# A change to a kernel

A Trainium2 kernel in raw Bass. Each change is traced through the code before it is run; then its result is given, and at the end why.

## The inputs

From the reference program:

~~~python
D_MODEL = 1024
BATCH = 1
SEQ = 512
DEPTH = 1
N_MIXERS = 2
POOL_EXPAND = 2
D_POOL = POOL_EXPAND * D_MODEL
POOL_WINDOWS = (2, 4, 8, 16)
N_POOL_GROUPS = len(POOL_WINDOWS)
POOL_GROUP = D_POOL // N_POOL_GROUPS
HEAD_DIM = 64
N_HEADS = D_MODEL // HEAD_DIM
N_KV = 4
HPG = N_HEADS // N_KV
D_ATT = N_HEADS * HEAD_DIM
D_KV = N_KV * HEAD_DIM
N_BRANCH = 3
CMP_BLOCK = 32
CMP_STRIDE = 16
CMP_HIDDEN = 4 * HEAD_DIM
SEL_BLOCK = 64
SEL_TOPN = 8
WINDOW = 256
Q_BLOCK = 64
NSA_SPLITS = (D_ATT, D_KV, D_KV, D_KV, D_KV, D_KV, D_KV, D_ATT, N_BRANCH * N_HEADS)
NSA_VALUE_SLOTS = (2, 4, 6)
D_NSA_IN = sum(NSA_SPLITS)
N_POOL_LAYERS = (DEPTH + N_MIXERS - 1) // N_MIXERS
N_NSA_LAYERS = DEPTH // N_MIXERS
DN_ALPHA = (2.0 * DEPTH) ** 0.25
DN_BETA = (8.0 * DEPTH) ** -0.25
LN_EPS = 1e-5
NEG_INF = -1e30
FORCE_SCORE = 1e9
CHUNK = 64
MIX_WIDTH = D_MODEL
CONV_W = MIX_WIDTH // 2
LRU_W = MIX_WIDTH - CONV_W
N_CONV_HEADS = 8
N_LRU_HEADS = 8
CONV_HD = CONV_W // N_CONV_HEADS
def setup_inputs(seed=0):
    out = dict(first_inputs(seed))
    for name, value in second_inputs(seed + 1).items():
        if name != "x":
            out[name + "_2"] = value
    return out
def setup_inputs(seed=0):
    import zlib
    import numpy as np
    out = dict(_drawn_inputs(seed))
    spreads = {}
    factors = {'pool_scale': 8.0,
     'norm1_g_2': 5.534,
     'conv_b_b_2': 3.409,
     'b_r_2': 21.672,
     'b_i_2': 8.0,
     'gn_a_2': 52.439,
     'gn_b_2': 59.463,
     'norm2_g_2': 25.721,
     'final_g_2': 25.55}
    for name, (base, spread) in spreads.items():
        noise = np.random.default_rng([zlib.crc32(name.encode()), seed]).standard_normal(out[name].shape)
        drawn = base * np.exp(spread * noise) if base else spread * noise
        out[name] = __import__('jax').numpy.asarray(drawn.astype(out[name].dtype))
    for name, factor in factors.items():
        out[name] = (out[name] * factor).astype(out[name].dtype)
    return out
~~~

## The kernel

This version passes the check below. Parts that the changes do not touch are left out, as marked.

~~~python
import concourse.bass as bass
from concourse import mybir
from contextlib import ExitStack
P = 128
T = 512
NT = T // P
DM = 1024
KD = DM // P
WINDOWS = (2, 4, 8, 16)
NG = len(WINDOWS)
GC = 4
PAD = 16
NKP = NG * GC
# ... lines 14 to 20 stand in the diff
TOPK = 16
NKEYS = 128
DKH = 64
RING = 8
STEPS = NT * HEADS
# ... lines 26 to 31 left out
C_CONVA, C_CONVB = 24, 36
# ... lines 33 to 39 stand in the diff
            return ctx.enter_context(nc.sbuf_tensor(name, shape, dt))
        def sem(name):
            return ctx.enter_context(nc.semaphore(name))
        xres = sb("xres", [P, NT, DM])
        ada = sb("ada", [P, 6, DM])
        lnw = sb("lnw", [P, 2, DM])
# ... lines 46 to 48 left out
        pars = sb("pars", [P, NPAR])
        cact = sb("cact", [P, KD])
        invcnt = sb("invcnt", [P, PAD])
        stats = sb("stats", [P, 16])
# ... lines 53 to 103 stand in the diff
        topv = sb("topv", [P, 2, TOPK])
        topi = sb("topi", [P, 2, TOPK], u32)
        topf = sb("topf", [P, 2, TOPK])
# ... lines 107 to 109 left out
        abf = sb("abf", [P, TOPK, 2])
        iota16 = sb("iota16", [P, TOPK])
        top1 = sb("top1", [P, 1])
# ... lines 113 to 129 stand in the diff
        grp_mm = sem("grp_mm")
        yin_ready = sem("yin_ready")
        acc_ready = sem("acc_ready")
        acc_mm = sem("acc_mm")
# ... lines 134 to 144 stand in the diff
            sem, ("xr_copied", "gg_ready", "gc_copied", "sig_ready", "sq_ready"))
        cx_ready, yb_ready, ya_ready, yT_ready = map(sem, ("cx_ready", "yb_ready", "ya_ready", "yT_ready"))
# ... lines 147 to 151 left out
        y2_mm, y2_read, h2_ready, h2_tr, h2T_ready = map(
            sem, ("y2_mm", "y2_read", "h2_ready", "h2_tr", "h2T_ready"))
        q_mm, q_copied, score_mm, score_ready = map(sem, ("q_mm", "q_copied", "score_mm", "score_ready"))
# ... lines 155 to 158 left out
        cur_ready, best_ready, exp_ready, idx_ready = map(sem, ("cur_ready", "best_ready", "exp_ready", "idx_ready"))
        dots_done, gelu_done, diag_ready = map(sem, ("dots_done", "gelu_done", "diag_ready"))
# ... lines 161 to 163 left out
        def row_on_all(row):
# ... lines 165 to 174 stand in the diff
                sp.dma_start(adaring[:, b % ADA_RING, :, :].rearrange("p k f -> p (k f)"),
                             w_ada[b, :, :]).then_inc(ada_arr[b % ADA_RING], 16)
            def load_grp(g):
# ... lines 178 to 241 stand in the diff
                sp.wait_ge(out_ready, t + 1)
                sp.dma_start(out[bass.ds(t * P, P), :], outb).then_inc(out_stored, 16)
                sp.wait_ge(out_stored, 16 * t + 16)
                sp.sem_inc(outb_free, 1)
        @block.gpsimd
        def _(pool):
# ... lines 248 to 251 left out
            nc.gpsimd.iota(invcnt[:, :], pattern=[[1, PAD]], base=1, channel_multiplier=0,
                           allow_small_or_imprecise_dtypes=True).then_inc(consts, 1)
# ... lines 254 to 262 stand in the diff
                    pool.sem_inc(pool_go, 1)
                    for n in range(TOPK):
                        pool.wait_ge(slot_free, 2 * TOPK * i + TOPK * e + n + 1)
                        pool.sem_inc(pool_go, 1)
                        nc.gpsimd.indirect_dma_start(
                            ring[:, n % RING, :], None, experts,
                            bass.IndirectOffsetOnAxis(ap=idx[:, e, n:n + 1], axis=0)).then_inc(arr[n % RING], 16)
# ... lines 270 to 278 stand in the diff
                def ada_sum(i):
                    pe.wait_ge(acc_ready, ADA_PER_G * g + i + 1)
                    if i < GC:
                        pe.wait_ge(z_ready, GC * g + i + 1)
                    else:
                        pe.wait_ge(ada_added, ADA_PER_G * g + i - 1)
                    bank = GC + i if i < GC else GC + i - 2
# ... lines 286 to 301 stand in the diff
                        ada_sum(4)
                        ada_sum(5)
                pe.wait_ge(m_ready, GC * g + GC)
                pe.wait_ge(grp_arr, 16 * g + 16)
                for d in range(GC):
                    for c in range(GC):
                        last = mm(ps[d][:, :], lhsT=wgrp[:, c, d * P:(d + 1) * P], rhs=pooled[:, c, :],
                                  start=(c == 0), stop=(c == GC - 1))
# ... lines 310 to 323 stand in the diff
                    bank = ps[t] if k < 4 else ps[4 + t]
                    last = nc.tensor.transpose(bank[:, (k % 4) * P:(k % 4 + 1) * P],
                                               h1tmp[:, t % 2, k * P:(k + 1) * P], ident[:, :])
                last.then_inc(h1_tr, 1)
            def head_means(n):
                pe.wait_ge(sq_ready, n + 1)
                if n:
# ... lines 331 to 353 stand in the diff
                        mm(ps[5][:, :], lhsT=bdr[:, j, :], rhs=cx[:, 0:T], start=True, stop=True).then_inc(gates_mm, 1)
                        mm(ps[6][:, :], lhsT=bdi[:, j, :], rhs=cx[:, 0:T], start=True, stop=True).then_inc(gates_mm, 1)
            head_means(2 * NJ - 2)
            head_means(2 * NJ - 1)
            pe.wait_ge(yT_ready, 2 * NJ)
            pe.wait_ge(wout2_in, 16)
# ... lines 360 to 413 left out
            with pe.Fori(0, NT, 1) as t:
# ... lines 415 to 417 left out
                with pe.Fori(0, HEADS // 2, 1) as i:
                    for e in range(2):
                        for n in range(TOPK):
                            pe.wait_ge(diag_ready, t * (HEADS * TOPK) + i * (2 * TOPK) + TOPK * e + n + 1)
                            for half in range(2):
                                last = mm(ps[half][:, :], lhsT=diag[:, n % RING, :],
                                          rhs=ring[:, n % RING, DM + half * T:DM + (half + 1) * T],
                                          start=False, stop=False)
                            last.then_inc(slot_free, 1)
                for half in range(2):
                    last = mm(ps[half][:, :].rearrange("p (a b) -> p a b", a=4), lhsT=zeros, rhs=zero_rows, start=False, stop=True)
# ... lines 429 to 434 stand in the diff
            nc.scalar.activation(lscr[:, 0, :], lscr[:, 0, :], ACT.Exp, scale=-1.0).then_inc(lam_exp, 1)
            act.wait_ge(lam_one, 2)
            nc.scalar.activation(lscr[:, 0, :], lscr[:, 0, :], ACT.Ln).then_inc(lam_ln, 1)
# ... lines 438 to 452 stand in the diff
            for t in range(NT + 1):
                if t < NT:
                    root(13, 2 * t + 1)
                    root(14, 2 * t + 2)
# ... lines 457 to 464 stand in the diff
                act.wait_ge(norm_mm, n + 1)
# ... lines 466 to 484 stand in the diff
                                         bias=pars[:, bias + j:bias + j + 1]).then_inc(sig_ready, 1)
# ... lines 486 to 493 stand in the diff
                nc.scalar.activation(sqb[:, 0:T], gg[:, 0:T], ACT.Square).then_inc(sq_ready, 1)
# ... lines 495 to 502 left out
            def copy_h2T(t):
                act.wait_ge(h2_tr, t + 1)
                for b in range(2):
                    dst = lnw if b == 0 else ada
                    nc.scalar.copy(dst[:, 0:2, :].rearrange("p a (k f) -> p (a k) f", k=2)[:, :, t * P:(t + 1) * P],
# ... lines 508 to 515 stand in the diff
            act.wait_ge(h2_ready, NT)
            for h in range(HEADS + 1):
                if h < HEADS:
                    act.wait_ge(q_mm, h + 1)
# ... lines 520 to 527 stand in the diff
                copy_h2T(t)
            for h in range(HEADS + 1):
                if h < HEADS:
                    act.wait_ge(q_mm, HEADS + h + 1)
                    nc.scalar.copy(qT[:, h % 2, P:T], ps[2 + h % 2][:, 0:T - P]).then_inc(q_copied, 1)
# ... lines 533 to 536 left out
            with act.Fori(0, NT, 1) as t:
                with act.Fori(0, HEADS // 2, 1) as i:
# ... lines 539 to 545 stand in the diff
                                                 dots[:, e, BATCH * b:BATCH * (b + 1)], ACT.Gelu).then_inc(gelu_done, 1)
                            if b == 3:
                                act.wait_ge(best_ready, step + 2)
                                nc.scalar.activation(best[:, :], best[:, :], ACT.Exp,
                                                     accum_out=esum[:, :]).then_inc(exp_ready, 1)
                root(14, 3 * NT + 1 + t)
# ... lines 552 to 557 stand in the diff
            nc.vector.memset(headmean[:, :], 0.0)
# ... lines 559 to 576 left out
            tt(lrate[:, :], lscr[:, 0, :], lscr[:, 1, :], ALU.add)
# ... lines 578 to 584 stand in the diff
                    dve.wait_ge(acc_mm, b - 1)
                dst = adaacc[:, b % 2, :]
                for k in range(KD):
                    w = adaring[:, b % ADA_RING, k, :]
                    if k == 0:
                        last = ts(dst, w, cact[:, 0:1], None, ALU.mult)
                    else:
                        dve.drain()
                        last = stt(dst, w, cact[:, k:k + 1], dst, ALU.mult, ALU.add)
                last.then_inc(acc_ready, 1)
                dve.wait_ge(acc_ready, b + 1)
                dve.sem_inc(ada_used, 1)
            def ada_add(b):
                dve.wait_ge(acc_mm, b + 1)
                q, c = b // 4, (b % 4) * ADA_W
# ... lines 600 to 605 stand in the diff
                    dve.drain()
                    last = stt(dst, dst, 1.0, ntmp[:, c:c + ADA_W], ALU.add, ALU.mult)
                last.then_inc(ada_added, 1)
            def window(g, s):
                w = WINDOWS[g]
                dve.wait_ge(u_ready, GC * g + s + 1)
                src, shift = upad[:, s, :], 1
# ... lines 613 to 649 left out
            def rms_scale(src, junk, col, nth):
# ... lines 651 to 654 left out
                ts(stats[:, col:col + 1], stats[:, col:col + 1], 1.0 / DM, EPS, ALU.mult, ALU.add).then_inc(var_ready, 1)
# ... lines 656 to 665 stand in the diff
                    stt(row[:, c], row[:, c], ALPHA, ps[4 * half + t][:, :], ALU.mult, ALU.add)
                    dve.drain()
                    nc.vector.bn_stats(stats[:, 6 * half:6 * half + 6], row[:, c])
# ... lines 669 to 680 left out
                if t >= 2:
                    dve.wait_ge(h1_tr, t - 1)
                rms_scale(row, h1, 14, 2 * t + 2)
# ... lines 684 to 689 stand in the diff
            dve.sem_inc(pads2, 1)
            def par(col, j):
                return pars[:, col + j:col + j + 1]
# ... lines 693 to 699 left out
            for j in range(NJ):
# ... lines 701 to 721 left out
                dve.drain()
# ... lines 723 to 729 stand in the diff
                w = C_CONVA + 3 * j
                ca = ya[:, 0:T]
                ts(ca, vp[:, 0:T], pars[:, w:w + 1], None, ALU.mult)
# ... lines 733 to 738 left out
                nc.vector.tensor_tensor_scan(h, a, u, 0.0, ALU.mult, ALU.add)
# ... lines 740 to 746 stand in the diff
            for t in range(NT):
                dve.wait_ge(y2_mm, 2 * t + 2)
                row, hrow = xres[:, t, :], h2[:, t, :]
                dve.drain()
                for half in range(2):
                    c = slice(half * T, (half + 1) * T)
                    last = tt(xtmp[:, c], ps[2 * t + half][:, :], ada[:, 2, c], ALU.mult)
# ... lines 754 to 761 left out
            def choose(part, to):
# ... lines 763 to 794 left out
                if part == 4:
# ... lines 796 to 802 left out
                    nc.vector.tensor_copy(idx[:, to, :], idxf).then_inc(idx_ready, 1)
                if part == 5:
                    nc.vector.reciprocal(esum[:, :], esum[:, :])
# ... lines 806 to 817 stand in the diff
            dve.sem_inc(vconsts, 1)
            dve.sem_inc(outb_free, 1)
            dve.wait_ge(fing_in, 16)
            slots = {0: [0], 1: [1], 2: [2], 3: [3, 4], 5: [5]}
            with dve.Fori(0, NT, 1) as t:
                nc.vector.tensor_copy(h2cur, h2[:, t, :])
                dve.drain()
                with dve.Fori(0, HEADS // 2, 1) as i:
                    for e in range(2):
                        step = t * HEADS + i * 2 + e
                        for b in range(TOPK // BATCH):
                            for n in range(BATCH * b, BATCH * (b + 1)):
                                dve.wait_ge(arr[n % RING], step * (16 * TOPK // RING) + 16 * (n // RING + 1))
                                urow = ring[:, n % RING, 0:DM]
                                nc.vector.tensor_tensor_reduce(
# ... lines 833 to 839 stand in the diff
                                dve.sem_inc(vec_go, 1)
                            for part in slots.get(b, ()):
                                choose(part, 1 - e)
                            dve.wait_ge(gelu_done, step * (TOPK // BATCH) + b + 1)
# ... lines 844 to 857 left out
def kernel(**inputs):
# ... lines 859 to 867 left out
    w_in = a["pool_w_in"][0].reshape(KD, P, 2, NG, GC, P)
    w_in = w_in.transpose(3, 2, 4, 1, 0, 5).reshape(NG, 2 * GC, P, DM)
    w_in2 = a["w_in_2"][0].reshape(KD, P, 5, NJ, P)
    w_in2 = w_in2[:, :, [3, 4, 1, 2, 0]].transpose(3, 2, 1, 0, 4).reshape(NJ, 5, P, DM)
    w_ada = a["w_ada_2"][0].reshape(KD, P, NADA, ADA_W).transpose(2, 1, 0, 3).reshape(NADA, P, KD * ADA_W)
    arrays = {
        "x": a["x"][0],
        "xT": a["x"][0].T,
        "par": np.concatenate([
            channels(a["c_2"]), channels(a["pool_scale"]), channels(a["conv_a_w_2"][0]),
            channels(a["conv_b_w_2"][0]), channels(a["conv_b_b_2"]), channels(a["b_r_2"].reshape(1, -1)),
            channels(a["b_i_2"].reshape(1, -1)), channels(a["lru_lambda_2"].reshape(1, -1)), channels(a["gn_a_2"]),
            channels(a["gn_b_2"])], axis=1),
# ... lines 881 to 887 stand in the diff
        "w_r": a["w_r_2"][0].reshape(NJ, 2, 64, 64).transpose(1, 2, 0, 3),
        "w_i": a["w_i_2"][0].reshape(NJ, 2, 64, 64).transpose(1, 2, 0, 3),
# ... lines 890 to 905 left out
~~~

## The check

Each version is built for the chip and then run in the instruction-level simulator with its race detector on. The run must end, and the outputs must be finite and agree with the reference within bounds. A version can fail by a data race, a semaphore race, a deadlock, NaN or inf, wrong values, a read of memory that it has not written, or a refusal by the build. The simulator fills memory that was never written with NaN and refuses most reads of bytes that still belong to an earlier tile.

## Change 1, to the kernel above

~~~diff
--- before.py
+++ after.py
@@ -14,7 +14,12 @@
 ADA_W = 256
 ADA_PER_G = 6
 NADA = NG * ADA_PER_G
-ADA_RING = 4
+ADA_RING = 2
+RAW = 3
+NIN = NG * 8
+NWO = 16
+NRES = 4
+MM2 = NIN + NWO - NRES
 NJ = 4
 XR, GR, GCT, XA, GB = range(5)
 HEADS = 8
@@ -33,7 +38,7 @@
 C_CBB, C_BR, C_BI, C_LAM, C_GNA, C_GNB, NPAR = 52, 56, 60, 64, 68, 72, 76
 def mixers_and_peer(nc, x, xT, par, ln_g, ln_b, w_in, w_grp, w_out, w_ada, b_ada, norm1, w_in2,
                     w_r, w_i, w_out2, norm2, w_q, keysT, experts, final_g, out):
-    f32, u32 = mybir.dt.float32, mybir.dt.uint32
+    f32, u32, f32r = mybir.dt.float32, mybir.dt.uint32, mybir.dt.float32r
     ALU, ACT, AX = mybir.AluOpType, mybir.ActivationFunctionType, mybir.AxisListType
     with ExitStack() as ctx:
         def sb(name, shape, dt=f32):
@@ -53,51 +58,61 @@
         lrate = sb("lrate", [P, NJ])
         lscr = sb("lscr", [P, 2, NJ])
         KB = 256
-        arena = sb("arena", [P, 156 * KB + 128])
+        ARENA = (nc.sbuf_base + 31) // 32 * 32
+        arena = sb("arena", [P, 156 * KB])
         def view(kb, n):
             at = int(kb * KB)
             return arena[:, at:at + n]
-        xT_s = view(0, KD * T).rearrange("p (k t) -> p k t", k=KD)
-        upad = view(16, GC * (PAD + T)).rearrange("p (c t) -> p c t", c=GC)
-        wa = view(24.25, PAD + T)
-        wb = view(26.3125, PAD + T)
-        pooled = view(28.375, GC * T).rearrange("p (c t) -> p c t", c=GC)
-        zs = view(36.375, GC * T).rearrange("p (c t) -> p c t", c=GC)
-        wgrp = view(44.375, GC * T).rearrange("p (c d) -> p c d", c=GC)
-        inring = view(52.375, 8 * DM).rearrange("p (s k f) -> p s k f", s=8, k=KD)
-        adaring = view(84.375, ADA_RING * KD * ADA_W).rearrange("p (r k f) -> p r k f", r=ADA_RING, k=KD)
-        yin = view(116.375, NKP * T).rearrange("p (c t) -> p c t", c=NKP)
-        adaacc = view(148.375, 2 * ADA_W).rearrange("p (a f) -> p a f", a=2)
-        ntmp = view(150.375, DM)
-        wout0 = view(84.375, NKP * T).rearrange("p (k f) -> p k f", k=NKP)
-        wout1 = view(52.375, NKP * T).rearrange("p (k f) -> p k f", k=NKP)
-        h1tmp = view(36.375, 2 * DM).rearrange("p (a f) -> p a f", a=2)
-        h1T = view(0, KD * T).rearrange("p (k t) -> p k t", k=KD)
-        in2 = view(16, 5 * DM).rearrange("p (s k f) -> p s k f", s=5, k=KD)
-        yT = view(36.375, 2 * NJ * T).rearrange("p (k t) -> p k t", k=2 * NJ)
-        wout2 = view(52.375, KD * DM).rearrange("p (k f) -> p k f", k=KD)
-        wq = view(84.375, KD * DM).rearrange("p (k f) -> p k f", k=KD)
-        tmp = [view(116.375 + 2.015625 * i, T + 4) for i in range(15)]
+        def parts(name, kb, slots, n):
+            t = nc.alloc_sbuf_tensor_at(name, [P, slots, 2, n], f32r, offset=ARENA + int(kb * 1024))
+            return t
+        xT_hl = parts("xT_hl", 0, KD, T)
+        raw = view(32, RAW * DM).rearrange("p (r f) -> p r f", r=RAW)
+        w_hl = parts("w_hl", 44, 2, DM)
+        adaring = view(60, ADA_RING * KD * ADA_W).rearrange("p (r k f) -> p r k f", r=ADA_RING, k=KD)
+        upad = view(76, GC * (PAD + T)).rearrange("p (c t) -> p c t", c=GC)
+        wa = view(84.25, PAD + T)
+        wb = view(86.3125, PAD + T)
+        pooled = view(88.375, GC * T).rearrange("p (c t) -> p c t", c=GC)
+        zs = view(96.375, GC * T).rearrange("p (c t) -> p c t", c=GC)
+        wgrp = view(104.375, GC * T).rearrange("p (c d) -> p c d", c=GC)
+        adaacc = view(112.375, 2 * ADA_W).rearrange("p (a f) -> p a f", a=2)
+        ntmp = view(114.375, DM)
+        xT_s = view(124, KD * T).rearrange("p (k t) -> p k t", k=KD)
+        yin = view(124, NKP * T).rearrange("p (c t) -> p c t", c=NKP)
+        yin_hi = nc.alloc_sbuf_tensor_at("yin_hi", [P, NKP, T], f32r, offset=ARENA)
+        yin_lo = nc.alloc_sbuf_tensor_at("yin_lo", [P, NKP, T], f32r, offset=ARENA + 124 * 1024)
+        wres_hl = parts("wres_hl", 60, NRES, DM)
+        h1tmp = view(96.375, 2 * DM).rearrange("p (a f) -> p a f", a=2)
+        h1T_hl = parts("h1T_hl", 0, KD, T)
+        wout2 = view(60, KD * DM).rearrange("p (k f) -> p k f", k=KD)
+        yT = view(92, 2 * NJ * T).rearrange("p (k t) -> p k t", k=2 * NJ)
+        tmp = [view(108 + 2.015625 * i, T + 4) for i in range(15)]
         xrp, cx, rt, iu, den, aa, om, hh, gg, gcs, vp, ya, sqa, sqb, rn = tmp
-        bdr = view(148.375, NJ * P).rearrange("p (j f) -> p j f", j=NJ)
-        bdi = view(150.375, NJ * P).rearrange("p (j f) -> p j f", j=NJ)
-        keys = view(152.375, HEADS * NKEYS).rearrange("p (h n) -> p h n", h=HEADS)
-        xtmp = view(116.375, DM)
-        h2 = view(0, NT * DM).rearrange("p (t f) -> p t f", t=NT)
-        ring = view(16, RING * 2 * DM).rearrange("p (r f) -> p r f", r=RING)
-        scores = view(116.375, (STEPS + 1) * 2 * NKEYS).rearrange("p (s n) -> p s n", s=STEPS + 1)
-        diag = view(84.375, RING * P).rearrange("p (r f) -> p r f", r=RING)
-        outb = view(88.375, DM)
-        zeros = view(92.375, P)
-        cur = view(80.0, 2 * NKEYS).rearrange("p (c n) -> p c n", c=2)
-        cand = view(81.0, TOPK * TOPK).rearrange("p (a b) -> p a b", a=TOPK)
-        hot = view(82.0, TOPK * 2 * TOPK).rearrange("p (k c a) -> p k c a", k=TOPK, c=2)
-        rest = view(149.5, 2 * NKEYS)
-        gate, dots, acts = (view(151.5 + 0.125 * i, 2 * TOPK).rearrange("p (e n) -> p e n", e=2) for i in range(3))
-        idxf = view(151.875, TOPK)
+        bdr = view(140, NJ * P).rearrange("p (j f) -> p j f", j=NJ)
+        bdi = view(142, NJ * P).rearrange("p (j f) -> p j f", j=NJ)
+        xtmp = view(124, DM)
+        wq = view(0, KD * DM).rearrange("p (k f) -> p k f", k=KD)
+        h2 = view(108, NT * DM).rearrange("p (t f) -> p t f", t=NT)
+        ring = view(32, RING * 2 * DM).rearrange("p (r f) -> p r f", r=RING)
+        scores = view(124, STEPS * 2 * NKEYS).rearrange("p (s n) -> p s n", s=STEPS)
+        cur = view(96, 2 * NKEYS).rearrange("p (c n) -> p c n", c=2)
+        cand = view(97, TOPK * TOPK).rearrange("p (a b) -> p a b", a=TOPK)
+        hot = view(98, TOPK * 2 * TOPK).rearrange("p (k c a) -> p k c a", k=TOPK, c=2)
+        rest = view(100, 2 * NKEYS)
+        keys = view(102, HEADS * NKEYS).rearrange("p (h n) -> p h n", h=HEADS)
+        diag = view(0, RING * P).rearrange("p (r f) -> p r f", r=RING)
+        outb = view(4, DM)
+        zeros = view(8, P)
+        gate, dots, acts = (view(106 + 0.125 * i, 2 * TOPK).rearrange("p (e n) -> p e n", e=2) for i in range(3))
+        idxf = view(106.5, TOPK)
         h2cur = ada[:, 2, :]
         qT = ada[:, 4, :].rearrange("p (a t) -> p a t", a=2)
         fing = ada[:, 3, :]
+        def hl_of(n):
+            if NIN + NWO - NRES <= n < NIN + NWO:
+                return wres_hl[:, n - (NIN + NWO - NRES), :, :]
+            return w_hl[:, n % 2, :, :]
         def h2T_of(k):
             return lnw[:, k // 2, (k % 2) * T:(k % 2 + 1) * T] if k < 4 else \
                 ada[:, (k - 4) // 2, (k % 2) * T:(k % 2 + 1) * T]
@@ -113,17 +128,20 @@
         esum = sb("esum", [P, 1])
         idx = sb("idx", [P, 2, TOPK], u32)
         ps = [ctx.enter_context(nc.psum_tensor(f"ps{i}", [P, T], f32)) for i in range(8)]
-        par_in, xT_in, bada_in, x_in, ln_in = map(sem, ("par_in", "xT_in", "bada_in", "x_in", "ln_in"))
-        in_arr = [sem(f"in_arr{s}") for s in range(8)]
+        par_in, bada_in, x_in, ln_in = map(sem, ("par_in", "bada_in", "x_in", "ln_in"))
+        xT_in = [sem(f"xT_in{i}") for i in range(KD // 2)]
+        raw_arr = [sem(f"raw_arr{r}") for r in range(RAW)]
+        hi_ready, lo_ready = sem("hi_ready"), sem("lo_ready")
+        w_mm = sem("w_mm")
+        x_hi, x_lo = sem("x_hi"), sem("x_lo")
+        yin_hi_ready, yin_lo_ready = sem("yin_hi_ready"), sem("yin_lo_ready")
+        h1_hi, h1_lo = sem("h1_hi"), sem("h1_lo")
         grp_arr, ntmp_in = sem("grp_arr"), sem("ntmp_in")
         ada_arr = [sem(f"ada_arr{r}") for r in range(ADA_RING)]
-        wout_arr = [sem(f"wout_arr{i}") for i in range(4)]
-        in2_arr = [sem(f"in2_arr{s}") for s in range(5)]
         bd_in, keys_in, wout2_in, wq_in, fing_in = map(sem, ("bd_in", "keys_in", "wout2_in", "wq_in", "fing_in"))
         consts = sem("consts")
         vconsts = sem("vconsts")
         cact_ready = sem("cact_ready")
-        in_mm = sem("in_mm")
         u_ready = sem("u_ready")
         z_ready = sem("z_ready")
         m_ready = sem("m_ready")
@@ -134,11 +152,10 @@
         ada_used = sem("ada_used")
         ada_added = sem("ada_added")
         yout_mm = sem("yout_mm")
-        h1_ready, h1_tr, h1T_ready = sem("h1_ready"), sem("h1_tr"), sem("h1T_ready")
+        h1_ready, h1_tr = sem("h1_ready"), sem("h1_tr")
         lam_exp, lam_one, lam_ln, lrate_ready = map(sem, ("lam_exp", "lam_one", "lam_ln", "lrate_ready"))
         bd_zero = sem("bd_zero")
         pads2 = sem("pads2")
-        in2_mm = sem("in2_mm")
         gates_mm = sem("gates_mm")
         norm_mm = sem("norm_mm")
         xr_copied, gg_ready, gc_copied, sig_ready, sq_ready = map(
@@ -165,10 +182,16 @@
             return row.rearrange("(a n) -> a n", a=1).to_broadcast([P, DM])
         @block.sync
         def _(sp):
-            def load_in(g, s):
-                if g:
-                    sp.wait_ge(in_mm, 8 * (g - 1) + s + 1)
-                sp.dma_start(inring[:, s, :, :].rearrange("p k f -> p (k f)"), w_in[g, s, :, :]).then_inc(in_arr[s], 16)
+            def load_chunk(n):
+                if n >= RAW:
+                    sp.wait_ge(lo_ready, n - RAW + 1)
+                if n < NIN:
+                    src = w_in[n // 8, n % 8, :, :]
+                elif n < NIN + NWO:
+                    src = w_out[n - NIN, :, :]
+                else:
+                    src = w_in2[(n - NIN - NWO) // 5, (n - NIN - NWO) % 5, :, :]
+                sp.dma_start(raw[:, n % RAW, :], src).then_inc(raw_arr[n % RAW], 16)
             def load_ada(b):
                 if b >= ADA_RING:
                     sp.wait_ge(ada_used, b - ADA_RING + 1)
@@ -178,64 +201,53 @@
                 if g:
                     sp.wait_ge(grp_mm, GC * g)
                 sp.dma_start(wgrp.rearrange("p c d -> p (c d)"), w_grp[g, :, :]).then_inc(grp_arr, 16)
-            sp.dma_start(pars[:, :], par).then_inc(par_in, 16)
-            load_in(0, 0)
             for k in range(0, KD, 2):
-                sp.dma_start(xT_s[:, k:k + 2, :], xT[k * P:(k + 2) * P, :].rearrange("(k p) t -> p k t", p=P)).then_inc(xT_in, 16)
-            load_in(0, 1)
+                sp.dma_start(xT_s[:, k:k + 2, :], xT[k * P:(k + 2) * P, :].rearrange("(k p) t -> p k t", p=P)).then_inc(xT_in[k // 2], 16)
+                if k == 0:
+                    load_chunk(0)
+                    sp.dma_start(pars[:, :], par).then_inc(par_in, 16)
+            load_chunk(1)
             load_ada(0)
-            load_in(0, 2)
-            load_in(0, 3)
-            for b in range(1, ADA_RING):
-                load_ada(b)
-            for s in range(4, 8):
-                load_in(0, s)
-            load_grp(0)
+            load_chunk(2)
+            load_ada(1)
             for n in range(6):
-                sp.dma_start(ada[:, n, :], row_on_all(b_ada[n * DM:(n + 1) * DM])).then_inc(bada_in, 16)
-            sp.dma_start(ntmp, row_on_all(norm1)).then_inc(ntmp_in, 16)
+                load_chunk(3 + n)
+                load_ada(2 + n)
+                if n == 2:
+                    load_grp(0)
             for g in range(1, NG):
                 for s in range(8):
-                    load_in(g, s)
-                    if s < ADA_PER_G:
-                        load_ada(ADA_PER_G * (g - 1) + s + ADA_RING)
-                load_grp(g)
+                    if 8 * g + s >= 9:
+                        load_chunk(8 * g + s)
+                    if 0 < s <= ADA_PER_G and ADA_PER_G * g + s - 1 >= 8:
+                        load_ada(ADA_PER_G * g + s - 1)
+                    if s == 5:
+                        load_grp(g)
                 if g == 1:
+                    sp.dma_start(lnw[:, 0, :], row_on_all(ln_g)).then_inc(ln_in, 16)
+                    sp.dma_start(lnw[:, 1, :], row_on_all(ln_b)).then_inc(ln_in, 16)
+                    sp.wait_ge(ada_added, 8)
+                    sp.dma_start(ntmp, row_on_all(norm2)).then_inc(ntmp_in, 16)
+                if g == 2:
                     for t in range(NT):
                         sp.dma_start(xres[:, t, :], x[t * P:(t + 1) * P, :]).then_inc(x_in, 16)
-                    sp.dma_start(lnw[:, 0, :], row_on_all(ln_g)).then_inc(ln_in, 16)
-                    sp.dma_start(lnw[:, 1, :], row_on_all(ln_b)).then_inc(ln_in, 16)
-                if g == 2:
-                    sp.wait_ge(ada_added, 8)
-                    sp.dma_start(ntmp, row_on_all(norm2)).then_inc(ntmp_in, 16)
-            for b in range(ADA_PER_G * (NG - 1) + ADA_RING, NADA):
-                load_ada(b)
-            sp.wait_ge(ada_used, NADA)
-            for i in range(2):
-                sp.dma_start(wout0[:, 8 * i:8 * i + 8, :].rearrange("p k f -> p (k f)"),
-                             w_out[0, :, 8 * i * T:(8 * i + 8) * T]).then_inc(wout_arr[i], 16)
-            sp.wait_ge(in_mm, 8 * NG)
-            for i in range(2):
-                sp.dma_start(wout1[:, 8 * i:8 * i + 8, :].rearrange("p k f -> p (k f)"),
-                             w_out[1, :, 8 * i * T:(8 * i + 8) * T]).then_inc(wout_arr[2 + i], 16)
-            sp.wait_ge(grp_mm, GC * NG)
-            for s in range(5):
-                sp.dma_start(in2[:, s, :, :].rearrange("p k f -> p (k f)"), w_in2[0, s, :, :]).then_inc(in2_arr[s], 16)
-            sp.wait_ge(ada_added, NADA)
-            sp.dma_start(keys.rearrange("p h n -> p (h n)"), keysT).then_inc(keys_in, 16)
+            for n in range(NIN, NIN + NWO + 2):
+                load_chunk(n)
+            sp.wait_ge(yout_mm, 2 * NT)
             sp.wait_ge(bd_zero, 2)
             for e in range(2):
                 r = slice(64 * e, 64 * e + 64)
                 sp.dma_start(bdr[r, :, r], w_r[e, :, :, :]).then_inc(bd_in, 16)
                 sp.dma_start(bdi[r, :, r], w_i[e, :, :, :]).then_inc(bd_in, 16)
-            sp.wait_ge(yout_mm, NT)
+            for n in range(NIN + NWO + 2, NIN + NWO + 5 * NJ):
+                load_chunk(n)
+                if n == NIN + NWO + 6:
+                    sp.wait_ge(h1_tr, NT)
+                    sp.dma_start(wout2.rearrange("p k f -> p (k f)"), w_out2).then_inc(wout2_in, 16)
+            sp.wait_ge(w_mm, MM2 + 5 * NJ)
             sp.dma_start(wq.rearrange("p k f -> p (k f)"), w_q).then_inc(wq_in, 16)
-            sp.wait_ge(yout_mm, 2 * NT)
-            sp.dma_start(wout2.rearrange("p k f -> p (k f)"), w_out2).then_inc(wout2_in, 16)
-            for j in range(1, NJ):
-                for s in range(5):
-                    sp.wait_ge(in2_mm, 5 * (j - 1) + s + 1)
-                    sp.dma_start(in2[:, s, :, :].rearrange("p k f -> p (k f)"), w_in2[j, s, :, :]).then_inc(in2_arr[s], 16)
+            sp.wait_ge(y2_mm, 2 * NT)
+            sp.dma_start(keys.rearrange("p h n -> p (h n)"), keysT).then_inc(keys_in, 16)
             sp.wait_ge(h2_ready, NT)
             sp.dma_start(fing, row_on_all(final_g)).then_inc(fing_in, 16)
             with sp.Fori(0, NT, 1) as t:
@@ -254,9 +266,18 @@
             pool.wait_ge(consts, 4)
             nc.gpsimd.affine_select(out=ident[:, :], in_=ident[:, :], compare_op=ALU.not_equal, fill=1.0,
                                     base=0, pattern=[[-1, P]], channel_multiplier=1).then_inc(consts, 1)
-            pool.wait_ge(ada_added, NADA)
+            def lo_part(n):
+                pool.wait_ge(hi_ready, n + 1)
+                nc.gpsimd.tensor_tensor(hl_of(n)[:, 1, :], raw[:, n % RAW, :], hl_of(n)[:, 0, :].bitcast(f32),
+                                        ALU.subtract).then_inc(lo_ready, 1)
+            for n in range(NIN + NWO + 2):
+                lo_part(n)
+            pool.wait_ge(yout_mm, 2 * NT)
             nc.gpsimd.memset(bdr, 0.0).then_inc(bd_zero, 1)
             nc.gpsimd.memset(bdi, 0.0).then_inc(bd_zero, 1)
+            for n in range(NIN + NWO + 2, NIN + NWO + 5 * NJ):
+                lo_part(n)
+            pool.wait_ge(y2_mm, 2 * NT)
             with pool.Fori(0, STEPS // 2, 1) as i:
                 for e in range(2):
                     pool.wait_ge(idx_ready, 2 * i + e + 1)
@@ -270,9 +291,18 @@
         @block.tensor
         def _(pe):
             mm = nc.tensor.matmul
+            def split_mm(dst, lhs, rhs, first, final):
+                mm(dst, lhsT=lhs[0], rhs=rhs[0], start=first, stop=False)
+                mm(dst, lhsT=lhs[0], rhs=rhs[1], start=False, stop=False)
+                return mm(dst, lhsT=lhs[1], rhs=rhs[0], start=False, stop=final)
+            def chunk_mm(dst, w, x_hl):
+                for k in range(KD):
+                    c = slice(k * P, (k + 1) * P)
+                    last = split_mm(dst, (w[:, 0, c], w[:, 1, c]), (x_hl[:, k, 0, :], x_hl[:, k, 1, :]), k == 0, k == KD - 1)
+                last.then_inc(w_mm, 1)
             pe.sem_inc(yin_ready, GC)
             pe.sem_inc(z_ready, GC)
-            pe.wait_ge(xT_in, 16 * KD // 2)
+            pe.wait_ge(x_lo, KD)
             pe.wait_ge(consts, 5)
             pe.wait_ge(vconsts, 1)
             with pe.Fori(0, NG, 1) as g:
@@ -286,16 +316,13 @@
                     mm(ps[bank][:, 0:ADA_W], lhsT=ones[:, :], rhs=adaacc[:, i % 2, :],
                        start=True, stop=True).then_inc(acc_mm, 1)
                 for s in range(2 * GC):
-                    pe.wait_ge(in_arr[s], 16 * g + 16)
+                    pe.wait_ge(lo_ready, 8 * g + s + 1)
                     if s < GC:
                         pe.wait_ge(yin_ready, GC * g + s + 1)
                     else:
                         k = s - GC
                         pe.wait_ge(ada_added, ADA_PER_G * g + (k + 1 if k < 2 else k + 3))
-                    for k in range(KD):
-                        last = mm(ps[s][:, :], lhsT=inring[:, s, k, :], rhs=xT_s[:, k, :],
-                                  start=(k == 0), stop=(k == KD - 1))
-                    last.then_inc(in_mm, 1)
+                    chunk_mm(ps[s][:, :], w_hl[:, s % 2, :, :], xT_hl)
                     if s < 4:
                         ada_sum(s)
                     if s == 4:
@@ -310,14 +337,27 @@
                     last.then_inc(grp_mm, 1)
             pe.wait_ge(yin_ready, GC + NKP)
             pe.wait_ge(ada_added, NADA)
-            for half, w in ((0, wout0), (1, wout1)):
+            def wout_mm(c, t, first, final):
+                bank = ps[4 * (c // 8) + t]
+                w = hl_of(NIN + c)
+                for i in range(2):
+                    k, f = 2 * (c % 8) + i, slice(i * T, (i + 1) * T)
+                    tok = slice(t * P, (t + 1) * P)
+                    last = split_mm(bank[:, :], (yin_hi[:, k, tok], yin_lo[:, k, tok]), (w[:, 0, f], w[:, 1, f]),
+                                    first and i == 0, final and i == 1)
+                return last
+            for c in range(NWO - NRES):
+                pe.wait_ge(lo_ready, NIN + c + 1)
+                pe.wait_ge(yin_lo_ready, min(2 * (c % 8) + 2, NKP))
                 for t in range(NT):
-                    for k in range(NKP):
-                        if t == 0 and k % 8 == 0:
-                            pe.wait_ge(wout_arr[2 * half + k // 8], 16)
-                        last = mm(ps[4 * half + t][:, :], lhsT=yin[:, k, t * P:(t + 1) * P], rhs=w[:, k, :],
-                                  start=(k == 0), stop=(k == NKP - 1))
-                    last.then_inc(yout_mm, 1)
+                    last = wout_mm(c, t, c % 8 == 0, c == 7)
+                last.then_inc(w_mm, 1)
+            pe.wait_ge(lo_ready, NIN + NWO)
+            pe.wait_ge(yin_lo_ready, NKP)
+            for t in range(NT):
+                for c in range(NWO - NRES, NWO):
+                    last = wout_mm(c, t, False, c == NWO - 1)
+                last.then_inc(yout_mm, 2)
             for t in range(NT):
                 pe.wait_ge(h1_ready, t + 1)
                 for k in range(KD):
@@ -331,23 +371,21 @@
                     pe.wait_ge(rn_ready, n)
                 mm(ps[7][:, :], lhsT=headmean[:, :], rhs=(sqb if n % 2 == 0 else sqa)[:, 0:T],
                    start=True, stop=True).then_inc(norm_mm, 1)
-            pe.wait_ge(h1T_ready, 2 * NT)
-            pe.wait_ge(bd_in, 64)
+            pe.wait_ge(h1_lo, 2 * NT)
             read_by = {XR: xr_copied, GR: gg_ready, GCT: gc_copied, XA: v_ready, GB: ya_ready}
             for j in range(NJ):
                 for s in range(5):
-                    pe.wait_ge(in2_arr[s], 16 * (j + 1))
+                    n = NIN + NWO + 5 * j + s
+                    pe.wait_ge(lo_ready, n + 1)
                     if j:
                         pe.wait_ge(read_by[s], j)
-                    for k in range(KD):
-                        last = mm(ps[s][:, :], lhsT=in2[:, s, k, :], rhs=h1T[:, k, :],
-                                  start=(k == 0), stop=(k == KD - 1))
-                    last.then_inc(in2_mm, 1)
+                    chunk_mm(ps[s][:, :], hl_of(n), h1T_hl)
                     if j and s == XR:
                         head_means(2 * j - 2)
                     if j and s == GR:
                         head_means(2 * j - 1)
                     if s == GCT:
+                        pe.wait_ge(bd_in, 64)
                         pe.wait_ge(cx_ready, j + 1)
                         if j:
                             pe.wait_ge(sig_ready, 2 * j)
@@ -429,6 +467,21 @@
                 last.then_inc(tile_mm, 1)
         @block.scalar
         def _(act):
+            def hi_part(n):
+                act.wait_ge(raw_arr[n % RAW], 16 * (n // RAW + 1))
+                if NIN + NWO - NRES <= n < NIN + NWO:
+                    act.wait_ge(ada_used, NADA)
+                elif n >= 2:
+                    act.wait_ge(w_mm, n - 1 - (NRES if n >= NIN + NWO else 0))
+                nc.scalar.copy(hl_of(n)[:, 0, :], raw[:, n % RAW, :]).then_inc(hi_ready, 1)
+            hi_part(0)
+            for k in range(KD):
+                act.wait_ge(xT_in[k // 2], 16)
+                nc.scalar.copy(xT_hl[:, k, 0, :], xT_s[:, k, :]).then_inc(x_hi, 1)
+            hi_part(1)
+            for n in range(6):
+                act.dma_start(ada[:, n, :], row_on_all(b_ada[n * DM:(n + 1) * DM])).then_inc(bada_in, 16)
+            act.dma_start(ntmp, row_on_all(norm1)).then_inc(ntmp_in, 16)
             act.wait_ge(par_in, 16)
             nc.scalar.activation(cact[:, :], pars[:, C_C:C_C + KD], ACT.Silu).then_inc(cact_ready, 1)
             act.wait_ge(lam_one, 1)
@@ -438,15 +491,22 @@
             act.wait_ge(vconsts, 1)
             for g in range(NG):
                 for s in range(GC):
-                    act.wait_ge(in_mm, 8 * g + s + 1)
+                    act.wait_ge(w_mm, 8 * g + s + 1)
                     if g:
                         act.wait_ge(m_ready, GC * (g - 1) + s + 1)
                     nc.scalar.copy(upad[:, s, PAD:], ps[s][:, :]).then_inc(u_ready, 1)
+                    hi_part(8 * g + s + 2)
                 for s in range(GC):
-                    act.wait_ge(in_mm, 8 * g + GC + s + 1)
+                    act.wait_ge(w_mm, 8 * g + GC + s + 1)
                     if g:
                         act.wait_ge(yin_ready, GC * g + s + 1)
                     nc.scalar.activation(zs[:, s, :], ps[GC + s][:, :], ACT.Silu).then_inc(z_ready, 1)
+                    hi_part(8 * g + GC + s + 2)
+            for c in range(NKP):
+                act.wait_ge(yin_ready, GC + c + 1)
+                nc.scalar.copy(yin_hi[:, c, :], yin[:, c, :]).then_inc(yin_hi_ready, 1)
+            for n in range(NIN + 2, NIN + NWO + 2):
+                hi_part(n)
             def root(col, nth):
                 act.wait_ge(var_ready, nth)
                 nc.scalar.activation(stats[:, col:col + 1], stats[:, col:col + 1], ACT.Sqrt).then_inc(root_ready, 1)
@@ -457,8 +517,8 @@
                 if t:
                     act.wait_ge(h1_tr, t)
                     for b in range(2):
-                        nc.scalar.copy(h1T[:, 4 * b:4 * b + 4, (t - 1) * P:t * P],
-                                       ps[4 * b + t - 1][:, :].rearrange("p (k f) -> p k f", k=4)).then_inc(h1T_ready, 1)
+                        nc.scalar.copy(h1T_hl[:, 4 * b:4 * b + 4, 0, (t - 1) * P:t * P],
+                                       ps[4 * b + t - 1][:, :].rearrange("p (k f) -> p k f", k=4)).then_inc(h1_hi, 1)
             act.wait_ge(lrate_ready, 1)
             act.wait_ge(pads2, 1)
             def head_root(n):
@@ -466,19 +526,25 @@
                 if n:
                     act.wait_ge(yT_ready, n)
                 nc.scalar.activation(rn[:, 0:T], ps[7][:, :], ACT.Sqrt, bias=stats[:, 15:16]).then_inc(rn_ready, 1)
+            def next_hi(i):
+                if i + 2 < 5 * NJ:
+                    hi_part(NIN + NWO + i + 2)
             for j in range(NJ):
-                act.wait_ge(in2_mm, 5 * j + XR + 1)
+                act.wait_ge(w_mm, MM2 + 5 * j + XR + 1)
                 nc.scalar.copy(xrp[:, 3:3 + T], ps[XR][:, :]).then_inc(xr_copied, 1)
+                next_hi(5 * j + XR)
                 if j:
                     head_root(2 * j - 2)
-                act.wait_ge(in2_mm, 5 * j + GR + 1)
+                act.wait_ge(w_mm, MM2 + 5 * j + GR + 1)
+                next_hi(5 * j + GR)
                 if j:
                     act.wait_ge(yT_ready, 2 * j - 1)
                 nc.scalar.activation(gg[:, 0:T], ps[GR][:, :], ACT.Gelu).then_inc(gg_ready, 1)
                 if j:
                     head_root(2 * j - 1)
-                act.wait_ge(in2_mm, 5 * j + GCT + 1)
+                act.wait_ge(w_mm, MM2 + 5 * j + GCT + 1)
                 nc.scalar.copy(gcs[:, 0:T], ps[GCT][:, :]).then_inc(gc_copied, 1)
+                next_hi(5 * j + GCT)
                 for n, (dst, bias) in enumerate(((rt, C_BR), (iu, C_BI))):
                     act.wait_ge(gates_mm, 2 * j + n + 1)
                     nc.scalar.activation(dst[:, 0:T], ps[5 + n][:, :], ACT.Sigmoid,
@@ -486,8 +552,10 @@
                 act.drain()
                 nc.scalar.activation(rt[:, 0:T], rt[:, 0:T], ACT.Tanh,
                                      scale=lrate[:, j:j + 1]).then_inc(tanh_ready, 1)
+                next_hi(5 * j + XA)
                 act.wait_ge(om_ready, j + 1)
                 nc.scalar.activation(om[:, 0:T], om[:, 0:T], ACT.Sqrt).then_inc(om_root, 1)
+                next_hi(5 * j + GB)
                 act.wait_ge(yb_ready, j + 1)
                 if j:
                     act.wait_ge(norm_mm, 2 * j - 1)
@@ -508,8 +576,12 @@
                                    ps[2 * t + b][:, :].rearrange("p (k f) -> p k f", k=4)).then_inc(h2T_ready, 1)
             def copy_score(h, t0, t1, bank, nth):
                 act.wait_ge(score_mm, nth)
+                s0 = t0 * HEADS + h - 1
                 for c in range(2):
-                    nc.scalar.copy(scores[:, t0 * HEADS + h:(t1 - 1) * HEADS + h + 1:HEADS, c * NKEYS:(c + 1) * NKEYS],
+                    if s0 < 0:
+                        nc.scalar.copy(cur[:, c, :], ps[bank + c][:, 0:NKEYS]).then_inc(score_ready, 1)
+                        continue
+                    nc.scalar.copy(scores[:, s0:s0 + (t1 - 1 - t0) * HEADS + 1:HEADS, c * NKEYS:(c + 1) * NKEYS],
                                    ps[bank + c][:, 0:(t1 - t0) * NKEYS].rearrange("p (t n) -> p t n", t=t1 - t0)
                                    ).then_inc(score_ready, 1)
             copy_h2T(0)
@@ -520,8 +592,6 @@
                     nc.scalar.copy(qT[:, h % 2, 0:P], ps[h % 2][:, 0:P]).then_inc(q_copied, 1)
                 if h:
                     copy_score(h - 1, 0, 1, 2 + 2 * ((h - 1) % 2), h)
-            act.drain()
-            nc.scalar.copy(cur.rearrange("p c n -> p (c n)"), scores[:, 0, :]).then_inc(cur_ready, 1)
             act.wait_ge(best_ready, 1)
             nc.scalar.activation(best[:, :], best[:, :], ACT.Exp, accum_out=esum[:, :]).then_inc(exp_ready, 1)
             for t in range(1, NT):
@@ -539,7 +609,7 @@
                     for e in range(2):
                         step = t * HEADS + i * 2 + e
                         act.wait_ge(idx_ready, step + 1)
-                        nc.scalar.copy(cur.rearrange("p c n -> p (c n)"), scores[:, step + 1, :]).then_inc(cur_ready, 1)
+                        nc.scalar.copy(cur.rearrange("p c n -> p (c n)"), scores[:, step, :]).then_inc(cur_ready, 1)
                         for b in range(TOPK // BATCH):
                             act.wait_ge(dots_done, step * TOPK + BATCH * (b + 1))
                             nc.scalar.activation(acts[:, e, BATCH * b:BATCH * (b + 1)],
@@ -552,6 +622,9 @@
         @block.vector
         def _(dve):
             tt, ts, stt = nc.vector.tensor_tensor, nc.vector.tensor_scalar, nc.vector.scalar_tensor_tensor
+            for k in range(KD):
+                dve.wait_ge(x_hi, k + 1)
+                tt(xT_hl[:, k, 1, :], xT_s[:, k, :], xT_hl[:, k, 0, :].bitcast(f32), ALU.subtract).then_inc(x_lo, 1)
             for b in (upad[:, :, 0:PAD], wa[:, 0:PAD], wb[:, 0:PAD]):
                 nc.vector.memset(b, 0.0)
             nc.vector.memset(stats[:, 15:16], EPS)
@@ -578,7 +651,6 @@
             dve.drain()
             ts(lrate[:, :], lrate[:, :], -4.0, None, ALU.mult).then_inc(lrate_ready, 1)
             dve.wait_ge(cact_ready, 1)
-            dve.wait_ge(bada_in, 96)
             def ada_block(b):
                 dve.wait_ge(ada_arr[b % ADA_RING], 16 * (b // ADA_RING + 1))
                 if b >= 2:
@@ -600,6 +672,7 @@
                 i = b % ADA_PER_G
                 bank = ps[GC + i if i < GC else GC + i - 2]
                 dst = ada[:, q, c:c + ADA_W]
+                dve.wait_ge(bada_in, 96)
                 last = tt(dst, bank[:, 0:ADA_W], dst, ALU.add)
                 if q in (1, 4):
                     dve.wait_ge(ntmp_in, 16 if q == 1 else 32)
@@ -656,10 +729,19 @@
                 dve.wait_ge(root_ready, nth)
                 nc.vector.reciprocal(stats[:, col:col + 1], stats[:, col:col + 1])
                 dve.drain()
+            for c in range(NKP):
+                dve.wait_ge(yin_hi_ready, c + 1)
+                tt(yin_lo[:, c, :], yin[:, c, :], yin_hi[:, c, :].bitcast(f32), ALU.subtract).then_inc(yin_lo_ready, 1)
+            def h1_lo_part(t):
+                dve.wait_ge(h1_hi, 2 * t + 2)
+                for b in range(2):
+                    dst = h1T_hl[:, 4 * b:4 * b + 4, :, t * P:(t + 1) * P]
+                    tt(dst[:, :, 1, :], ps[4 * b + t][:, :].rearrange("p (k f) -> p k f", k=4),
+                       dst[:, :, 0, :].bitcast(f32), ALU.subtract).then_inc(h1_lo, 1)
             dve.wait_ge(x_in, 16 * NT)
             dve.wait_ge(ln_in, 32)
             for t in range(NT):
-                dve.wait_ge(yout_mm, NT + t + 1)
+                dve.wait_ge(yout_mm, 2 * (t + 1))
                 row, h1 = xres[:, t, :], h1tmp[:, t % 2, :]
                 for half in range(2):
                     c = slice(half * T, (half + 1) * T)
@@ -684,6 +766,8 @@
                 stt(h1, row, stats[:, 14:15], ada[:, 1, :], ALU.mult, ALU.mult)
                 dve.drain()
                 tt(h1, h1, ada[:, 0, :], ALU.add).then_inc(h1_ready, 1)
+            for t in range(NT):
+                h1_lo_part(t)
             nc.vector.memset(xrp[:, 0:3], 0.0)
             nc.vector.memset(vp[:, 0:2], 0.0)
             dve.drain()
@@ -723,7 +807,7 @@
                 stt(o, a, 1.0, o, ALU.add, ALU.mult)
                 dve.drain()
                 ts(o, o, 0.0, None, ALU.max).then_inc(om_ready, 1)
-                dve.wait_ge(in2_mm, 5 * j + XA + 1)
+                dve.wait_ge(w_mm, MM2 + 5 * j + XA + 1)
                 dve.wait_ge(gc_copied, j + 1)
                 tt(vp[:, 2:2 + T], gcs[:, 0:T], ps[XA][:, :], ALU.mult).then_inc(v_ready, 1)
                 dve.drain()
@@ -740,7 +824,7 @@
                 dve.drain()
                 dve.wait_ge(gg_ready, j + 1)
                 tt(y, y, h, ALU.mult).then_inc(yb_ready, 1)
-                dve.wait_ge(in2_mm, 5 * j + GB + 1)
+                dve.wait_ge(w_mm, MM2 + 5 * j + GB + 1)
                 tt(ca, ca, ps[GB][:, :], ALU.mult).then_inc(ya_ready, 1)
             head_norm(2 * NJ - 2)
             head_norm(2 * NJ - 1)
@@ -806,12 +890,12 @@
                     dve.drain()
                     ts(gate[:, to, :], best[:, :], esum[:, 0:1], None, ALU.mult)
                     dve.drain()
-            dve.wait_ge(cur_ready, 1)
+            dve.wait_ge(score_ready, 2)
             for part in range(5):
                 choose(part, 0)
             dve.wait_ge(exp_ready, 1)
             choose(5, 0)
-            nc.vector.memset(scores[:, STEPS, :], 0.0)
+            nc.vector.memset(scores[:, STEPS - 1, :], 0.0)
             dve.wait_ge(score_ready, STEPS)
             nc.vector.memset(zeros, 0.0)
             dve.drain()
@@ -833,7 +917,7 @@
                                     out=urow, in0=urow, in1=h2cur, scale=1.0, scalar=0.0, op0=ALU.mult,
                                     op1=ALU.add, accum_out=dots[:, e, n:n + 1]).then_inc(dots_done, 1)
                             if b == 0:
-                                dve.wait_ge(cur_ready, step + 2)
+                                dve.wait_ge(cur_ready, step + 1)
                                 dve.sem_inc(vec_go, 1)
                             if b == 5:
                                 dve.wait_ge(exp_ready, step + 2)
@@ -881,7 +965,7 @@
         "ln_g": a["ln_g"][0], "ln_b": a["ln_b"][0],
         "w_in": w_in,
         "w_grp": a["pool_w_grp"][0].reshape(NG, GC, P, T).transpose(0, 2, 1, 3).reshape(NG, P, GC * T),
-        "w_out": a["pool_w_out"][0].reshape(NKP, P, 2, T).transpose(2, 1, 0, 3).reshape(2, P, NKP * T),
+        "w_out": a["pool_w_out"][0].reshape(8, 2, P, 2, T).transpose(3, 0, 2, 1, 4).reshape(NWO, P, DM),
         "w_ada": w_ada,
         "b_ada": a["b_ada_2"][0], "norm1": a["norm1_g_2"][0],
         "w_in2": w_in2,
~~~

### Trace

1. The diff in order.
- Constants: `ADA_RING` 2, `RAW` 3, NIN=32, NWO=16, NRES=4, MM2=44.
- Arena: 156 KiB, re-laid; float32r tensors placed over it by `alloc_sbuf_tensor_at`.
- Semaphores: `raw_arr`, `hi_ready`, `lo_ready`, `w_mm`, `x_hi/x_lo`, `yin_*`, `h1_*`; the `in_arr`, `wout_arr`, `in2_arr` families go.
- SP: one chunk stream through `raw`; some loads move to Activation.
- Pool: `lo_part`. PE: `split_mm`, `chunk_mm`, `wout_mm`. ACT: `hi_part`. DVE: `x_lo`, `yin_lo`, `h1_lo_part`.
- Scores shift down one slot; step 0 goes straight into `cur`. Host: `w_out` is repacked.

2. Space, in KiB. xT_hl 0-32, raw 32-44, w_hl 44-60, adaring 60-76, upad 76-84.25, wa/wb to 88.375, pooled to 96.375, zs to 104.375, wgrp to 112.375, adaacc to 114.375, ntmp to 118.375, yin 124-156. `yin_lo` ends at 124+32=156, the arena's end. The arena shrinks by 512 bytes, so growth is no concern. `ARENA` is the rounded `nc.sbuf_base` taken just before the arena, so the offsets line up if the allocator rounds likewise; that is the builder's matter.

3. Raw ring. Chunk n lands in slot n%3 after `lo_ready >= n-2`, when chunk n-3 was subtracted; `lo_part` waits for `hi_ready`, so both readers are finished. The ACT wait `16 * (n // RAW + 1)` is 16 for n=2 and 32 for n=3. The next DMA on that semaphore starts only after the previous wait passed, so no foreign increment can meet it.

4. `w_hl` reuse. `hi_part(n)` waits `w_mm >= n-1`. n=2 waits 1, which is chunk 0. n=34 waits 33, the first wout chunk. n=48 waits 48-1-4=43: slot 0 was last used by chunk 42, the 43rd increment. n=49 waits 44, chunk 43. n=50 waits 45, chunk 48. Total is 32+12+20=64=MM2+20, the value SP awaits before `wq`. The counts agree.

5. Resident chunks 44-47 sit at 60-92, over adaring, upad, wa, wb and part of pooled. Is `ada_used >= NADA` enough? It covers adaring, but not the group matmuls' reads of pooled. However ACT has already passed `act.wait_ge(yin_ready, GC + c + 1)` for c=15, and the last yin follows the last group matmul, so pooled and the window buffers are dead. SP writes only raw. That overlap is ordered.

6. `yin_hi` at 0-32 replaces xT_hl. ACT writes it after its own wait for `w_mm` 32, so every reader of xT_hl has completed. yin replaces xT_s from group 0 on: the DVE itself reads xT_s and drains before it writes yin, and its `x_hi` waits cover ACT's reads. `yin_lo` overwrites yin elementwise after `yin_hi_ready`. PE waits `yin_lo_ready` per pair: min(2*(c%8)+2, 16).

7. Could the streams deadlock in the first group? SP order is chunk 0, 1, ada 0, chunk 2, ada 1, then chunk 3, ada 2 (`ada_used` 1), chunk 4, ada 3, chunk 5, ada 4 and on. PE after slice s needs block s for `ada_sum(s)` up to s=3, and blocks 4 and 5 after slice 4. Blocks 0 and 1 need no recycling; block 2 needs `acc_mm` 1, and ada 2 needs only block 0. Chunk 7 needs `lo_ready` 5, hence `w_mm` 3. All of this runs forward.

8. Middle group, g=1: chunk 12 is issued after ada 8, which waits `ada_used` 7, block 6. PE consumes block 6 after chunk 8, already loaded. ada 9 waits block 7, chunk 13, then ada 10 waits block 8. `load_grp(1)` waits `grp_mm` 4, done before chunk 8's matmuls. The wait for `ada_added` 8 closes in g=1. The last ada is 18+6-1=23 in g=3. The DVE order inside the group is left out, but PE's order fixes when each block is needed.

9. Wout. Host layout gives chunk half*8+pair, with i selecting k=2*pair+i; `wout_mm` uses exactly that k and bank `4 * (c // 8) + t`. Start falls at c=0 and c=8, i=0; stop at c=7 and c=15. Banks hold one open group each, so `first_mm` clears nothing foreign. `last.then_inc(yout_mm, 2)` gives 2(t+1), as the DVE awaits, and 8 for SP and Pool. Is an increment of 2 legal? The Trainium skill's key constraints speak of compute semaphores incrementing by 1; no printed check refuses a larger immediate, so some risk remains.

10. h1. ACT copies banks t and 4+t to h1T_hl after `h1_tr`; transposes follow all wout matmuls on PE, and the Trainium skill's tensor-engine page says matmuls complete in program order, so yin_hi is free. The DVE subtracts after `h1_hi >= 2t+2`, one PSUM operand each. PE reuses the banks only after `h1_lo` 8.

11. Second mixer. `next_hi(i)` waits `w_mm` 45+i, chunk 48+i's own matmul. XA's needs chunk 51, prepared by `next_hi` at GR; GB's chunk 52 by GCT; the next XR by XA. PE at XA additionally waits `v_ready` j, from the previous trip. bdr/bdi are cleared after `yout_mm` 8, and chunk 50 follows their DMA. SP's `h1_tr` stall is independent. wout2 lands on wres after `yout_mm` 8. No cycle appears.

12. Late buffers. wq (0-32) follows `w_mm` 64. keys at 102-106 lie in yT, and their DMA waits `y2_mm` 8. Ring 32-96 covers wout2 and part of yT; Pool waits `y2_mm` 8. diag, outb and zeros sit in wq; the zeros memset follows `score_ready` 32. xtmp shares scores slots 0-3, but ACT starts after `h2_ready` NT.

13. Scores. For t0=1, h=7: s0=14, slots 14, 22, 30. Slot 31 is memset. For t0=0, h=0 goes to `cur`, awaited by `score_ready` 2. Step 0 then loads slot 0 (h=1); `cur_ready` is step+1. Slot 31 is read at step 31 as zeros. Consistent.

14. Legality and values: f32r outputs come from ACT copies and from Pool/DVE subtracts, with all operands SBUF on Pool; both matmul operands are f32r. hi·hi+hi·lo+lo·hi loses only lo·lo. `bada_in` moved into `ada_add` before the first read of ada; `ntmp_in` 16 then 32 is ordered by `ada_added` 8.

15. Weighing: no fault is established. The riskiest new access is ACT writing wres over pooled, closed by the `yin_ready` waits for c=15; the residual doubts are the increment of 2 and the overlapped placement. The forecast is a pass.

Verdict before the run: it passes the check (chance of passing: 75 in 100).

### Result

The version passed the check.

## Why change 1 passed

A near version failed with a semaphore race:

~~~text
SemaphoreRace: PE (I-1402) increments semaphore 113:w_mm from 44 to 48 and is not ordered after Activation (I-2811)'s wait for it >= 43, which can be met by PE (I-1277) (incremented it to 43) and also by this update: on hardware the wait may pass after either.
~~~

From that version to this one (the hunks that bear on the fault; one other is left out):

~~~diff
--- before.py
+++ after.py
@@ -20,4 +20,5 @@
 NWO = 16
 NRES = 4
+MM2 = NIN + NWO - NRES
 NJ = 4
 XR, GR, GCT, XA, GB = range(5)
@@ -244,5 +245,5 @@
                     sp.wait_ge(h1_tr, NT)
                     sp.dma_start(wout2.rearrange("p k f -> p (k f)"), w_out2).then_inc(wout2_in, 16)
-            sp.wait_ge(w_mm, NIN + NWO + 5 * NJ)
+            sp.wait_ge(w_mm, MM2 + 5 * NJ)
             sp.dma_start(wq.rearrange("p k f -> p (k f)"), w_q).then_inc(wq_in, 16)
             sp.wait_ge(y2_mm, 2 * NT)
@@ -357,5 +359,4 @@
                     last = wout_mm(c, t, False, c == NWO - 1)
                 last.then_inc(yout_mm, 2)
-            pe.sem_inc(w_mm, NRES)
             for t in range(NT):
                 pe.wait_ge(h1_ready, t + 1)
@@ -472,5 +473,5 @@
                     act.wait_ge(ada_used, NADA)
                 elif n >= 2:
-                    act.wait_ge(w_mm, n - 1 - (NRES if n in (NIN + NWO, NIN + NWO + 1) else 0))
+                    act.wait_ge(w_mm, n - 1 - (NRES if n >= NIN + NWO else 0))
                 nc.scalar.copy(hl_of(n)[:, 0, :], raw[:, n % RAW, :]).then_inc(hi_ready, 1)
             hi_part(0)
@@ -530,10 +531,10 @@
                     hi_part(NIN + NWO + i + 2)
             for j in range(NJ):
-                act.wait_ge(w_mm, NIN + NWO + 5 * j + XR + 1)
+                act.wait_ge(w_mm, MM2 + 5 * j + XR + 1)
                 nc.scalar.copy(xrp[:, 3:3 + T], ps[XR][:, :]).then_inc(xr_copied, 1)
                 next_hi(5 * j + XR)
                 if j:
                     head_root(2 * j - 2)
-                act.wait_ge(w_mm, NIN + NWO + 5 * j + GR + 1)
+                act.wait_ge(w_mm, MM2 + 5 * j + GR + 1)
                 next_hi(5 * j + GR)
                 if j:
@@ -542,5 +543,5 @@
                 if j:
                     head_root(2 * j - 1)
-                act.wait_ge(w_mm, NIN + NWO + 5 * j + GCT + 1)
+                act.wait_ge(w_mm, MM2 + 5 * j + GCT + 1)
                 nc.scalar.copy(gcs[:, 0:T], ps[GCT][:, :]).then_inc(gc_copied, 1)
                 next_hi(5 * j + GCT)
@@ -807,5 +808,5 @@
                 dve.drain()
                 ts(o, o, 0.0, None, ALU.max).then_inc(om_ready, 1)
-                dve.wait_ge(w_mm, NIN + NWO + 5 * j + XA + 1)
+                dve.wait_ge(w_mm, MM2 + 5 * j + XA + 1)
                 dve.wait_ge(gc_copied, j + 1)
                 tt(vp[:, 2:2 + T], gcs[:, 0:T], ps[XA][:, :], ALU.mult).then_inc(v_ready, 1)
@@ -824,5 +825,5 @@
                 dve.wait_ge(gg_ready, j + 1)
                 tt(y, y, h, ALU.mult).then_inc(yb_ready, 1)
-                dve.wait_ge(w_mm, NIN + NWO + 5 * j + GB + 1)
+                dve.wait_ge(w_mm, MM2 + 5 * j + GB + 1)
                 tt(ca, ca, ps[GB][:, :], ALU.mult).then_inc(ya_ready, 1)
             head_norm(2 * NJ - 2)
~~~

The place where the version could most easily have broken is the chunk counter `w_mm`, because the four resident chunks add nothing to it. `chunk_mm` and the first wout loop give 32 + 12 = 44 = `MM2`, and the second mixer adds 20. Every later wait subtracts the gap: `hi_part` uses `n - 1 - (NRES if n >= NIN + NWO else 0)`, so n=48 awaits 43, and the mixer waits start at `MM2 + 5 * j`. Each value is reached by one completion, in `chunk_mm` or in the first wout loop.

The near version filled the gap with `pe.sem_inc(w_mm, NRES)`. Its message shows PE raising `w_mm` from 44 to 48 while Activation's wait for at least 43 was not ordered before it. 43 is what both versions compute for n=48, and no other printed wait on `w_mm` asks for 43, so that wait is `hi_part(48)`. It stands after the `yin_hi` copies, and nothing made PE's bare increment follow it, or follow the completion of the matmul that raised `w_mm` to 43. Here the bare increment is gone. The next `w_mm` increment, by chunk 48, follows `pe.wait_ge(lo_ready, n + 1)`, which needs `hi_part(48)` and, in ACT order, the earlier waits. The rule comes from the message, for a bare increment: where it could also meet a wait, it must be ordered after that wait or after the increments that the wait counted. The matmuls' own increments keep it in the second way: chunk 43 raises `w_mm` to 44 after `lo_ready` 44, which needs only `hi_part(43)`, but its matmuls complete after those of chunk 42, which raised it to 43, and the version passes.

The trace in hindsight. The forecast was right. Step 4 came nearest: its counts 43, 44, 45 and 64 recount correctly, but it tested the values and not whether a bare increment could also meet a wait; this version has none on `w_mm`.

Step 5, "SP writes only raw", holds for the chunk stream up to `yout_mm` 8 but is too broad as written: after that SP also loads bdr, bdi and wout2, though nothing it writes reaches the resident chunks before their reads.

Step 8, "The last ada is 18+6-1=23 in g=3", recounts correctly.

The result settles the doubts on the increment of 2 and the placement for this build and simulator; on the chip, not run. Step 8 leans on left-out DVE lines.

To carry over. When one counter serves a stream of which some items do not increment it, check both that every wait subtracts the gap and that no bare catch-up increment can meet a wait which another engine has not yet passed, unless it is ordered after the increments that the wait counts.
